# A change to a kernel

A Trainium2 kernel in raw Bass. Each change is traced through the code before it is run; then its result is given, and at the end why.

## The inputs

From the reference program:

~~~python
D_MODEL = 1024
BATCH = 1
SEQ = 256
DEPTH = 1
D_MIX = D_MODEL
D_CONV = D_MIX // 2
CONV_GROUPS = 8
CONV_GROUP_DIM = D_CONV // CONV_GROUPS
CONV_WIDTH = 3
GDN_HEADS = 4
GDN_HEAD_DIM = (D_MIX - D_CONV) // GDN_HEADS
GDN_WIDTH = GDN_HEADS * GDN_HEAD_DIM
GDN_CONV_WIDTH = 4
GDN_CHUNK = 64
D_FF = 2816
NORM_EPS = 1e-6
D_IN_PROJ = 3 * D_CONV + 4 * GDN_WIDTH + 2 * GDN_HEADS
CONV_DIM = 1024
CONV_KERNEL = 31
N_HEADS = 8
QK_NOPE_DIM = 128
QK_ROPE_DIM = 64
V_HEAD_DIM = 128
Q_LORA_RANK = 384
KV_LORA_RANK = 256
ROPE_THETA = 10000.0
Q_BLOCK = 128
D_FF_2 = 4 * D_MODEL
N_BRANCHES = 2
EPS = 1e-6
IN_WIDTHS = (2 * CONV_DIM, Q_LORA_RANK, KV_LORA_RANK, QK_ROPE_DIM, N_BRANCHES * D_MODEL)
IN_DIM = sum(IN_WIDTHS)
IN_SPLIT = tuple(int(v) for v in np.cumsum(IN_WIDTHS)[:-1])
_drawn_inputs = setup_inputs
def setup_inputs(seed=0):
    out = dict(first_inputs(seed))
    for name, value in second_inputs(seed + 1).items():
        if name != "x":
            out[name + "_2"] = value
    return out
def setup_inputs(seed=0):
    import zlib
    import numpy as np
    out = dict(_drawn_inputs(seed))
    spreads = {}
    factors = {'gdn_A_log': 3.783,
     'gdn_dt_bias': 8.0,
     'gdn_out_norm': 3.848,
     'ffn2_norm': 3.378,
     'b_ada_2': 3.886,
     'g_pre_mix_2': 7.503,
     'g_post_mix_2': 8.0,
     'g_pre_mlp_2': 8.0,
     'g_post_mlp_2': 8.0,
     'conv_b_2': 52.902,
     'conv_norm_g_2': 7.974,
     'conv_norm_b_2': 64.0,
     'q_norm_g_2': 8.0,
     'kv_norm_g_2': 8.0}
    for name, (base, spread) in spreads.items():
        noise = np.random.default_rng([zlib.crc32(name.encode()), seed]).standard_normal(out[name].shape)
        drawn = base * np.exp(spread * noise) if base else spread * noise
        out[name] = __import__('jax').numpy.asarray(drawn.astype(out[name].dtype))
    for name, factor in factors.items():
        out[name] = (out[name] * factor).astype(out[name].dtype)
    return out
~~~

## The kernel

This version passes the check below. Parts that the changes do not touch are left out, as marked.

~~~python
from contextlib import ExitStack
import numpy as np
import concourse.bass as bass
from concourse import mybir
F32 = mybir.dt.float32
F32R = mybir.dt.float32r
BF16 = mybir.dt.bfloat16
I32 = mybir.dt.int32
ACT = mybir.ActivationFunctionType
ALU = mybir.AluOpType
AX_X = mybir.AxisListType.X
P = 128
T = 256
D = 1024
KT = D // P
# ... lines 16 to 19 left out
HEADS = 4
DH = 128
CH = 128
UNITS = HEADS * (T // CH)
LEVELS = 7
MIX_COLS = 3592
TAPS = 31
PAD = TAPS - 1
NH = 8
NOPE = 128
ROPE = 64
Q_LAT = 384
# ... lines 32 to 39 stand in the diff
ATT_SCALE = float((NOPE + ROPE) ** -0.5)
SLOTS = 3
SLAB = 2048
ADA_TILES = 6 * KT
ADA_STEPS = ADA_TILES // 2
ADA_MIX = 4
_at = 0
C = {}
for _name, _width in (("ident", P), ("ones", P), ("eps", 1), ("inv_freq", 1), ("qk_scale", 1), ("swap", P),
                      ("causal", 3 * P), ("upper", P), ("levels", LEVELS * P), ("row_of", 64), ("grp_row_of", 32),
                      ("row_sel", 8 * P), ("grp_sel", 4 * P), ("restart", T)):
    C[_name] = _at
# ... lines 52 to 65 left out
STAGE_ROWS = tuple(_rows)
def constants():
    t = np.zeros((P, N_CONST), np.float32)
    p = np.arange(P)
    def put(name, a):
        t[:a.shape[0], C[name]:C[name] + a.shape[1]] = a
    put("ident", np.eye(P))
    put("ones", np.ones((P, P)))
    swap = np.zeros((P, P))
# ... lines 75 to 86 left out
    diag = np.where(p[:, None] >= p[None, :], 0.0, -1e30)
    put("causal", np.concatenate([diag, np.zeros((P, P)), diag], 1))
    row_of = np.zeros((P, 8, 8))
# ... lines 90 to 92 left out
    grp = np.zeros((P, 4, 8))
    sel = np.zeros((8, 4, P))
# ... lines 95 to 101 left out
    rs = np.zeros((8, 8, P))
# ... lines 103 to 105 left out
    restart = np.ones((8, T))
    restart[:, ::CH] = 0
    put("restart", restart)
    freq = 1.0 / np.power(np.float32(10000.0), np.arange(0, ROPE, 2, dtype=np.float32) / np.float32(ROPE)).astype(np.float32)
    put("inv_freq", freq.astype(np.float32)[p % (ROPE // 2)][:, None])
    put("eps", np.full((P, 1), EPS))
    qk = np.ones((8, 1))
# ... lines 113 to 115 left out
def slab_plan():
# ... lines 117 to 126 left out
    plan.extend([("glu", n) for n in range(8)] + [("lat", n) for n in range(3)])
# ... lines 128 to 130 left out
    for phase in ("attn_out", "conv_out", "w_out"):
        plan.extend([(phase, n) for n in range(4)])
# ... lines 133 to 137 left out
SEQUENCES = {
# ... lines 139 to 149 left out
    "resid_ready": (("x_in", 4), ("ffn1_resid", 4), ("mix_resid", 4), ("ffn2_resid", 4), ("x3", 4), ("x4", 4)),
# ... lines 151 to 163 left out
PLAN = slab_plan()
SLAB_OF = {entry: s for s, entry in enumerate(PLAN)}
FIRST = {}
# ... lines 167 to 174 left out
def slab_dmas(s):
    phase, step = PLAN[s]
    if phase == "mix" and step == MIX_AB:
        return 2
    if phase == "lat" and step == 2:
        return 3
    return {"uq": 3, "ukv": 2}.get(phase, 1)
def landed(s):
    return 16 * sum(slab_dmas(n) for n in range(s % SLOTS, s + 1, SLOTS))
def two_pi():
    c1 = 6.28125
    c2 = float((np.float32(2 * np.pi - c1).view(np.uint32) & np.uint32(0xFFFFF000)).view(np.float32))
    return c1, c2, float(np.float32(2 * np.pi - c1 - c2))
# ... lines 188 to 193 left out
    def sync(self):
        self.engine.wait_ge(self.semaphore, self.n)
def slab_floats(s):
    phase, step = PLAN[s]
    if phase == "mix" and step == MIX_AB:
        return KT * P
    if phase == "uq":
        return 3 * 512
    return SLAB
def two_blocks(nc, a):
    with ExitStack() as ctx:
# ... lines 205 to 226 left out
        hid = sb("hid", [P, 4, 2 * T])
# ... lines 228 to 235 left out
        work2 = sb("work2", [P, 13560])
# ... lines 237 to 239 left out
        tap_mem = tiles(pt_mem[:, 6 * P:6 * P + 2 * T], 2)
        ps = [ctx.enter_context(nc.psum_tensor(f"ps{i}", [P, 512], F32)) for i in range(8)]
        def const(name, width, rows=P):
            return con[0:rows, C[name]:C[name] + width]
        ident, ones = const("ident", P), const("ones", P)
        eps = const("eps", 1)
# ... lines 246 to 251 left out
        def pair(ap):
            return ap.rearrange("p (m t) -> p m t", m=2)
        def spread(ap, n):
            return ap.unsqueeze(1).to_broadcast([ap.shape[0], n, ap.shape[1]])
# ... lines 256 to 290 left out
        small = tiles(hid[0:8, :, :].rearrange("p n t -> p (n t)"), 8)
        b_mat = w_sq[:, 0:1024]
        UW = T + PAD
        upad = tiles(w2(KT * UW), KT)
# ... lines 295 to 302 left out
        w_v = w2(2048)
        v = tiles(w_v, 2)
        kr_raw = w2(T)
        kr = w2(T)
        cosines = w2(T)
        sines = w2(T)
        stage = tiles(lt_mat[:, 0:512], 4)
        lat = tiles(w_v[:, 0:5 * T], 5)
        lat_sq = tiles(w_qr[:, 0:5 * T], 5)
        v_sq = tiles(w_v, KT)
        ln_squares = tiles(w_qr, KT)
        upad_out = w_qr.rearrange("p (a n) -> p a n", a=2)
        score = [hid[:, n, 0:3 * P] for n in range(2)]
        prob = [hid[:, 2 + n, 0:3 * P] for n in range(2)]
# ... lines 317 to 320 left out
        def S(name):
            name = SHARED.get(name, (name, 0))[0]
            if name not in named:
                named[name] = sem("s_" + name)
            return named[name]
        def at(name, count):
            return S(name), count + SHARED.get(name, (name, 0))[1]
# ... lines 328 to 330 left out
        taken = sem("taken")
# ... lines 332 to 341 left out
        def _(sp):
# ... lines 343 to 345 left out
            def free(s):
                if not isinstance(s, int) or s >= SLOTS:
                    sp.wait_ge(low_done, s - SLOTS + 1)
            def wide(s, slot_of, w, c0):
                free(s)
                sp.dma_start(slot(slot_of, KT), rows[w][:, :, bass.ds(c0, 256)]).then_inc(slot_loaded[slot_of % SLOTS], 16)
            def deep(s, slot_of, w, step):
                free(s)
                sp.dma_start(slot(slot_of, 2), rows[w][:, bass.ds(step * 2, 2), :]).then_inc(slot_loaded[slot_of % SLOTS], 16)
            def modulation(step):
                if not isinstance(step, int) or step:
                    sp.wait_ge(*at("ada_free", step))
                sp.dma_start(ada_raw[:, :, :], rows["w_ada_2"][:, :, bass.ds(step * 256, 256)]).then_inc(S("ada_loaded"), 16)
            def ffn(name, w_in, w_out, start):
# ... lines 360 to 368 left out
                with sp.Fori(0, FF_STEPS - start) as i:
# ... lines 370 to 376 left out
            sp.dma_start(sq.rearrange("p (a b) t -> p a (b t)", a=2), x_rows).then_inc(S("x_loaded"), 16)
            ffn("ffn1", "ffn1_w_in", "ffn1_w_out", 2)
            for n, c0 in enumerate(MIX_COL):
                s = FIRST["mix"] + n
                if n == MIX_AB:
                    free(s)
                    dst = raw[:, s % SLOTS, 0:KT * P].rearrange("p (k m) -> p k m", k=KT)
                    for m, c in ((0, 3584), (32, 3588)):
                        sp.dma_start(dst[:, :, m:m + HEADS], rows["w_mix_in"][:, :, c:c + HEADS])\
                            .then_inc(slot_loaded[s % SLOTS], 16)
                else:
                    wide(s, s, "w_mix_in", c0)
                if n % 4 == 3:
                    modulation(FF_STEPS - 1 + n // 4)
            modulation(FF_STEPS - 1 + 3)
            for n in range(4):
                wide(FIRST["mix_out"] + n, FIRST["mix_out"] + n, "w_mix_out", 256 * n)
            ffn("ffn2", "ffn2_w_in", "ffn2_w_out", 2)
            uq = rows["w_uq_2"].rearrange("p k (h c) -> p k h c", c=NOPE + ROPE)
            ukv = rows["w_ukv_2"].rearrange("p k (h c) -> p k h c", c=2 * P)
            column = {"gate_b": ("w_in_2", 3776), "gate_a": ("w_in_2", 2752), "attn_out": ("w_attn_out_2", 0),
# ... lines 398 to 406 stand in the diff
                    w, c0 = column[phase]
                    wide(s, s, w, c0 + 256 * n)
                elif phase == "lat" and n < 2:
                    wide(s, s, "w_in_2", gq + 256 * n)
                elif phase == "lat":
                    free(s)
                    for m, c, width in ((0, gq + 512, 128), (128, gq + 640, ROPE), (192, gq + 640, ROPE)):
                        sp.dma_start(slot(s, KT)[:, :, m:m + width], rows["w_in_2"][:, :, c:c + width])\
                            .then_inc(slot_loaded[s % SLOTS], 16)
                elif phase == "uq":
                    free(s)
                    for k in range(3):
                        dst = slot(s, 3)[:, k, :]
                        if n < 2:
                            dst, src = dst.rearrange("p (h c) -> p h c", h=4), uq[:, k, 4 * n:4 * n + 4, 0:NOPE]
                        else:
                            dst, src = dst.rearrange("p (h c) -> p h c", h=NH), uq[:, k, :, NOPE:NOPE + ROPE]
                        sp.dma_start(dst, src).then_inc(slot_loaded[s % SLOTS], 16)
                else:
                    free(s)
                    for k in range(2):
                        dst = slot(s, 2)[:, k, :].rearrange("p (h c) -> p h c", h=NH)
                        sp.dma_start(dst, ukv[:, k, :, n * P:(n + 1) * P]).then_inc(slot_loaded[s % SLOTS], 16)
            s0 = FIRST["mlp_in"]
            wide(s0, s0, "w_mlp_in_2", 0)
            with sp.Fori(0, (MLP_STEPS - 1) // SLOTS) as i:
# ... lines 433 to 437 left out
            for n, (half, tk) in enumerate(OUT_ORDER):
                sp.wait_ge(*at("out_ready", n + 1))
                sp.dma_start(out_rows[:, tk, half * 512:(half + 1) * 512], upad_out[:, tk, half * 512:(half + 1) * 512])\
                    .then_inc(S("stored"), 16)
            sp.wait_ge(*at("stored", 64))
        @block.gpsimd
        def _(pool):
            ps_ = Steps(pool, s_pstep)
# ... lines 446 to 448 left out
            def modulation(step):
                flat = ada_raw[:, :, :].rearrange("p k m -> p (k m)")
                pool.wait_ge(*at("ada_loaded", step * 16 + 16))
                pool.tensor_tensor(ada_raw[:, :, :], ada_raw[:, :, :], c_act[:, :].unsqueeze(2).to_broadcast([P, KT, 256]),
                                   ALU.mult).then_inc(S("ada_part"), 1)
                pool.wait_ge(*at("ada_part", step * 3 + 1))
                pool.tensor_tensor(flat[:, 0:1024], flat[:, 0:1024], flat[:, 1024:2048], ALU.add).then_inc(S("ada_part"), 1)
                pool.wait_ge(*at("ada_part", step * 3 + 2))
                pool.tensor_tensor(flat[:, 0:512], flat[:, 0:512], flat[:, 512:1024], ALU.add).then_inc(S("ada_part"), 1)
                pool.wait_ge(*at("ada_part", step * 3 + 3))
                if not isinstance(step, int) or step:
                    pool.wait_ge(*at("ada_taken", step))
                pool.tensor_tensor(ada_sum[:, :], flat[:, 0:256], flat[:, 256:512], ALU.add).then_inc(S("ada_free"), 1)
            def squares(n, ready, dst):
                for b in range(4):
                    pool.wait_ge(*at(ready, b + 1))
                    pool.tensor_tensor(dst[:, 2 * b:2 * b + 2, :], resid[:, 2 * b:2 * b + 2, :], resid[:, 2 * b:2 * b + 2, :],
# ... lines 466 to 477 left out
            ps_(pool.tensor_tensor(body, body, cc[:, :, :], ALU.mult))
            ps_.sync()
            for k in range(3):
                for t in range(4):
                    dst = cc if k == 0 else g_row
                    ins = pool.tensor_scalar(dst[:, t, :], mpad[:, t, k:k + T], col("conv_short_w", 4 * k + t), 0.0, ALU.mult,
                                             ALU.add)
                ps_(ins)
                ps_.sync()
                if k:
                    ps_(pool.tensor_tensor(cc[:, :, :], cc[:, :, :], g_row[:, :, :], ALU.add))
                    ps_.sync()
            pool.tensor_tensor(cc[:, :, :], cc[:, :, :], cb[:, :, :], ALU.mult).then_inc(S("short_y"), 1)
            pool.wait_ge(*at("short_y", 1))
            pool.tensor_tensor(sq[:, 4:8, :], cc[:, :, :], cc[:, :, :], ALU.mult).then_inc(S("short_sq"), 1)
            modulation(FF_STEPS + 2)
            squares("n3", "mix_resid", sq)
            with pool.Fori(0, FF_STEPS - 1) as i:
                modulation(i + (FF_STEPS - 1 + ADA_MIX))
# ... lines 497 to 502 stand in the diff
                for k in range(TAPS):
                    for n, t in enumerate(group):
                        if k == 0:
                            ins = pool.tensor_scalar(conv[:, t, :], upad[:, t, 0:T], tap(0, t), col("conv_b_2", t), ALU.mult,
                                                     ALU.add)
                        else:
                            ins = pool.tensor_scalar(tap_mem[:, n, :], upad[:, t, k:k + T], tap(k, t), 0.0, ALU.mult, ALU.add)
                    ps_(ins)
                    ps_.sync()
                    if k:
                        ins = pool.tensor_tensor(sums, sums, tap_mem[:, :, :], ALU.add)
                        if k < TAPS - 1:
                            ps_(ins)
                            ps_.sync()
                        else:
                            ins.then_inc(S("long_conv"), 1)
        @block.scalar
        def _(act):
# ... lines 521 to 536 left out
            def root(n, src, dst, width):
                act.wait_ge(*at(n + "_stat", 1))
                act.activation(dst, src, ACT.Sqrt, scale=1.0 / width, bias=eps[0:dst.shape[0], :]).then_inc(S(n + "_std"), 1)
            def ffn(name):
                s0 = FIRST[name + "_gate"]
                def silu(count):
                    act.wait_ge(*at(name + "_gate", count))
                    act.activation(hid[:, 1, :], hid[:, 0, :], ACT.Silu).then_inc(S(name + "_silu"), 1)
                def round_hidden(count):
                    act.wait_ge(*at(name + "_h", count))
                    act.activation(fh[:, :, :], pair(hid[:, 3, :]), ACT.Copy).then_inc(S(name + "_fh"), 1)
# ... lines 548 to 567 left out
            for name, (g, r) in VECS.items():
                src = a[name]
                if name == "conv_short_w" or name == "gdn_conv_w":
                    src = src[0].rearrange("k (t p) -> (k t) p", p=P)
                elif name == "final_norm":
                    src = src.rearrange("(t p) -> t p", p=P)
                elif name == "gdn_out_norm":
                    src = src
                else:
                    src = src.rearrange("a (t p) -> (a t) p", p=P)
                act.dma_start(stage[r:r + src.shape[0], g, :], src).then_inc(S(f"vec{g}_loaded"), 16)
# ... lines 579 to 620 left out
            for n in range(2):
                act.wait_ge(*at("g_spread", n + 1))
                act.activation(g_row[:, 2 * n:2 * n + 2, :], pair(ps[n][:, :]), ACT.Copy).then_inc(S("g_row"), 1)
# ... lines 624 to 638 left out
            for u in range(UNITS):
                dst = k_dec[:, u * P:(u + 1) * P] if u < 4 else k_be[:, (u - 4) * P:(u - 3) * P]
                scale = cols[:, 20 + u:21 + u] if u < 4 else cols[:, 28 + u - 4:29 + u - 4]
                act.activation(dst, ps[2 + u // 4][:, (u % 4) * P:(u % 4 + 1) * P], ACT.Copy, scale=scale)\
# ... lines 643 to 676 left out
            for t in range(KT):
                act.wait_ge(*at("ffn2_resid", t // 2 + 1))
                act.activation(qn[:, t, :], resid[:, t, :], ACT.Square, scale=col("final_norm", t)).then_inc(S("fg_sq"), 1)
            root("f", ps[6][:, 0:T], std[:, :], D)
            act.wait_ge(*at("m2", 1))
            act.activation(kr, kr_raw, ACT.Sqrt, scale=1.0 / D, bias=eps).then_inc(S("g_std"), 1)
            for t in range(KT):
                act.wait_ge(*at("h_f", t + 1))
                act.activation(xh[:, t, :], kn[:, t, :], ACT.Identity, bias=ada[:, t:t + 1]).then_inc(S("h_xh"), 1)
            for n in range(4):
                s = FIRST["glu"] + 2 * n
                cast(s + 3)
                act.wait_ge(taken, s + 2)
                if n:
                    act.wait_ge(*at("glu", n))
                act.activation(hid[:, 0, :], ps[5 + 2 * (n % 2)][:, :], ACT.Sigmoid).then_inc(S("glu_sig"), 1)
                cast(s + 4)
            s = FIRST["lat"]
            for n in range(3):
                cast(s + n + 3)
                act.wait_ge(taken, s + n + 1)
                bank = ps[4 + n % 2]
                if n < 2:
                    act.activation(lat[:, 2 * n:2 * n + 2, :], pair(bank[:, :]), ACT.Copy).then_inc(S("lat"), 1)
                else:
                    act.activation(lat[:, 4, :], bank[:, 0:T], ACT.Copy).then_inc(S("lat"), 1)
                    act.activation(kr_raw, bank[:, T:2 * T], ACT.Copy).then_inc(S("lat"), 1)
            act.wait_ge(*at("lat", 4))
            act.activation(lat_sq, lat[:, :, :], ACT.Square).then_inc(S("lat_sq"), 1)
            def gate_logits(phase, n, bank):
                s = SLAB_OF[phase, n]
                cast(s + 3)
                act.wait_ge(taken, s + 1)
                act.activation(gate_mem[phase][:, 2 * n:2 * n + 2, :], pair(bank[:, :]), ACT.Copy).then_inc(S("logits"), 1)
            act.wait_ge(*at("angles", 1))
            act.activation(sines, sines, ACT.Sin).then_inc(S("rope_tables"), 1)
            act.activation(cosines, cosines, ACT.Sin).then_inc(S("rope_tables"), 1)
            gate_logits("gate_b", 0, ps[5])
            act.wait_ge(*at("lat_stat", 1))
            act.activation(hid[:, 0, 0:T], ps[6][:, 0:T], ACT.Sqrt, scale=1.0 / Q_LAT, bias=eps).then_inc(S("lat_std"), 1)
            act.activation(hid[:, 0, T:2 * T], ps[6][:, T:2 * T], ACT.Sqrt, scale=1.0 / KV_LAT, bias=eps).then_inc(S("lat_std"), 1)
            for t in range(5):
                act.wait_ge(*at("lat_n", 1))
                gain = col("q_norm_g_2", t) if t < 3 else col("kv_norm_g_2", t - 3)
                act.activation(yh[:, t, :], lat[:, t, :], ACT.Copy, scale=gain).then_inc(S("lat_yh"), 1)
            gate_logits("gate_b", 1, ps[4])
            for n in range(3):
                s = FIRST["uq"] + n
                cast(s + 3)
                act.wait_ge(taken, s + 1)
                dst = qn[:, 4 * n:4 * n + 4, :] if n < 2 else qr_raw[:, :, :]
                for b in range(2):
                    act.activation(dst[:, 2 * b:2 * b + 2, :], pair(ps[2 * n + b][:, :]), ACT.Copy).then_inc(S("q"), 1)
# ... lines 730 to 732 left out
            for b, bank in enumerate(KEY_BANKS):
                act.activation(kn[:, 2 * b:2 * b + 2, :], pair(ps[bank][:, :]), ACT.Copy).then_inc(S("k"), 1)
# ... lines 735 to 758 left out
            for h in range(NH + 2):
                if h in GATE_AT_HEAD:
                    gate_logits(*GATE_AT_HEAD[h], ps[6 + GATE_AT_HEAD[h][1] % 2])
# ... lines 762 to 790 left out
            for n in range(4):
                s = FIRST["w_out"] + n
                act.wait_ge(taken, s + 1)
                act.activation(conv[:, 2 * n:2 * n + 2, :], pair(ps[4 + n % 2][:, :]), ACT.Copy).then_inc(S("y"), 1)
# ... lines 795 to 808 left out
            def square(count):
                act.wait_ge(*at("mlp_relu", count))
                act.activation(fh[:, :, :], pair(hid[:, 0, :]), ACT.Square).then_inc(S("mlp_fh"), 1)
# ... lines 812 to 829 left out
            for n in range(4):
                act.activation(v_sq[:, 2 * n:2 * n + 2, :], pair(ps[n][:, :]), ACT.Square).then_inc(S("z_sq"), 1)
# ... lines 832 to 837 left out
        def _(dve):
            st = Steps(dve, s_vstep)
            def sub(s):
                n = slab_floats(s)
                dve.wait_ge(high_done, s + 1)
                dve.tensor_tensor(wl[:, s % SLOTS, 0:n], raw[:, s % SLOTS, 0:n], wh[:, s % SLOTS, 0:n].bitcast(F32),
                                  ALU.subtract).then_inc(low_done, 1)
            def sub_in_loop(s, i, per):
                dve.wait_ge(high_done, i * per + (s + 1))
                dve.tensor_tensor(wl[:, s % SLOTS, :], raw[:, s % SLOTS, :], wh[:, s % SLOTS, :].bitcast(F32),
                                  ALU.subtract).then_inc(low_done, 1)
            def norm_in(n, gain):
                for t in range(KT):
                    dve.wait_ge(*at(n + "_xh", t + 1))
                    dve.scalar_tensor_tensor(xl[:, t, :], resid[:, t, :], col(gain, t), xh[:, t, :].bitcast(F32),
                                             ALU.mult, ALU.subtract).then_inc(S(n + "_xl"), 1)
            def inverse(n, dst, src):
                dve.wait_ge(*at(n + "_std", 1))
                dve.reciprocal(dst, src).then_inc(S(n + "_rstd"), 1)
                dve.wait_ge(*at(n + "_rstd", 1))
            def scaled(dst, bank, r=rstd):
                return dve.tensor_tensor(dst, pair(bank[:, :]), spread(r[:, :], 2), ALU.mult)
            def ffn(name, n):
                s0 = FIRST[name + "_gate"]
                def gate(s, count):
                    dve.wait_ge(taken, s + 1)
                    scaled(pair(hid[:, 0, :]), ps[4]).then_inc(S(name + "_gate"), 1)
                def up(s, count):
                    dve.wait_ge(taken, s + 1)
                    scaled(pair(hid[:, 2, :]), ps[5]).then_inc(S(name + "_up"), 1)
                def hidden(count):
                    dve.wait_ge(*at(name + "_silu", count))
                    dve.wait_ge(*at(name + "_up", count))
                    dve.tensor_tensor(hid[:, 3, :], hid[:, 1, :], hid[:, 2, :], ALU.mult).then_inc(S(name + "_h"), 1)
                def rest(count):
                    dve.wait_ge(*at(name + "_fh", count))
                    dve.tensor_tensor(fl[:, :, :], pair(hid[:, 3, :]), fh[:, :, :].bitcast(F32), ALU.subtract)\
# ... lines 875 to 877 left out
                sub(s0 + 3)
                up(s0 + 1, 1)
                sub(s0 + 4)
# ... lines 881 to 893 left out
                for b in range(4):
                    dve.scalar_tensor_tensor(resid[:, 2 * b:2 * b + 2, :], pair(ps[b][:, :]), 0.5,
                                             resid[:, 2 * b:2 * b + 2, :], ALU.mult, ALU.add).then_inc(S(name + "_resid"), 1)
                if name == "ffn2":
                    sub(s + 3)
            dve.wait_ge(*at("x_turned", 4))
            for b in range(4):
                dve.tensor_copy(resid[:, 2 * b:2 * b + 2, :], pair(ps[4 + b][:, :])).then_inc(S("x_in"), 1)
# ... lines 902 to 906 left out
            for s in range(SLOTS):
                sub(s)
            dve.wait_ge(*at("vec_turned", 2))
            for g in range(1, 4):
                ins = dve.tensor_copy(vec[:, g, 0:STAGE_ROWS[g]], ps[1][:, g * P:g * P + STAGE_ROWS[g]])
            ins.then_inc(S("vec"), 1)
# ... lines 913 to 915 left out
            sub(FIRST["mix"] + 2)
# ... lines 917 to 920 left out
            def evac(n, dst):
                dve.wait_ge(taken, s0 + n + 1)
                scaled(dst, ps[4 + n % 2]).then_inc(S("mix_evac"), 1)
                dve.wait_ge(*at("mix_evac", n + 1))
            for n in range(6):
                evac(n, qkvp[:, 2 * n:2 * n + 2, 3:3 + T])
                for k in range(4):
                    for t in (2 * n, 2 * n + 1):
                        if k == 0:
                            ins = dve.tensor_scalar(qkv[:, t, :], qkvp[:, t, 0:T], col("gdn_conv_w", t), None, ALU.mult)
                        else:
                            ins = dve.scalar_tensor_tensor(qkv[:, t, :], qkvp[:, t, k:k + T], col("gdn_conv_w", 12 * k + t),
                                                           qkv[:, t, :], ALU.mult, ALU.add)
                        if k == 3:
                            ins.then_inc(S("conv4_done"), 1)
                    if k < 3:
                        st(ins)
                        st.sync()
                sub(s0 + n + 3)
# ... lines 940 to 944 left out
            dve.tensor_scalar(small[0:4, 0, :], small[0:4, 0, :], a_log[:, 1:2], None, ALU.add).then_inc(S("mix_evac"), 1)
# ... lines 946 to 949 left out
            dve.tensor_scalar(small[0:8, 7, :], small[0:8, 7, :], const("qk_scale", 1, 8), None, ALU.mult).then_inc(S("qk_row"), 1)
            sub(s0 + MIX_AB + 3)
            dve.wait_ge(*at("ab_exp", 1))
            dve.tensor_scalar(small[0:4, 3, :], small[0:4, 2, :], 1.0, None, ALU.add).then_inc(S("ab_one"), 1)
            evac(7, cc[:, 0:2, :])
            dve.wait_ge(*at("ab_ln", 1))
            st(dve.tensor_scalar(small[0:4, 3, :], small[0:4, 3, :], 1.0, None, ALU.subtract))
# ... lines 957 to 959 left out
            dve.tensor_tensor(small[0:4, 4, :], small[0:4, 4, :], small[0:4, 1, :], ALU.add)
            st(dve.tensor_tensor(small[0:4, 3, :], small[0:4, 3, :], small[0:4, 1, :], ALU.add))
# ... lines 962 to 968 left out
            st(dve.scalar_tensor_tensor(small[0:4, 4, :], small[0:4, 0, :], 0.0, small[0:4, 4, :], ALU.max, ALU.add))
# ... lines 970 to 972 left out
            dve.tensor_tensor_scan(g_cum[0:4, :], const("restart", T, 4), small[0:4, 4, :], 0.0, ALU.mult, ALU.add)\
                .then_inc(S("g_cum"), 1)
            sub(s0 + 7 + 3)
            dve.wait_ge(*at("qk_spread", 4))
            for b in range(4):
                dve.tensor_tensor(qkv[:, 2 * b:2 * b + 2, :], qkv[:, 2 * b:2 * b + 2, :], pair(ps[b][:, :]), ALU.mult)\
                    .then_inc(S("qk_n"), 1)
            evac(8, cc[:, 2:4, :])
            sub(s0 + 8 + 3)
            for b in range(2):
                dve.wait_ge(*at("b_spread", b + 1))
                dve.tensor_tensor(kb[:, 2 * b:2 * b + 2, :], k_n[:, 2 * b:2 * b + 2, :], pair(ps[2 + b][:, :]), ALU.mult)\
# ... lines 985 to 990 left out
            for u in range(UNITS):
                c, h = u // HEADS, u % HEADS
                ins = dve.tensor_scalar(dt_mat[:, u * P:(u + 1) * P], g_row[:, h, c * CH:(c + 1) * CH], cols[:, u:u + 1], 0.0,
                                        ALU.subtract, ALU.min)
            st(ins)
            dve.tensor_tensor(cols[:, 24:28], g_row[:, :, CH - 1], cols[:, 0:4], ALU.subtract).then_inc(S("dt_diff"), 1)
            sub(s0 + 9 + 3)
# ... lines 998 to 1007 left out
            st(dve.tensor_tensor(tiles(dt_mat, UNITS), tiles(dt_mat, UNITS), spread(const("upper", P), UNITS), ALU.mult))
            sub(s0 + 10 + 3)
            st.sync()
            for b in range(2):
                dve.wait_ge(*at("at_mm", b + 1))
                ins = dve.tensor_tensor(at_mat[:, b * 512:(b + 1) * 512], ps[b][:, :], dt_mat[:, b * 512:(b + 1) * 512], ALU.mult)
            ins.then_inc(S("at_done"), 1)
# ... lines 1015 to 1018 left out
            sub(s0 + 11 + 3)
# ... lines 1020 to 1025 left out
            def level(i, last=False):
# ... lines 1027 to 1032 left out
                for b in range(2):
                    for n, m in enumerate((t_mat, tt_mat)):
                        dve.wait_ge(*at("inv_y", i * 4 + (2 * b + n + 1)))
                        dve.tensor_tensor(m[:, b * 512:(b + 1) * 512], m[:, b * 512:(b + 1) * 512], ps[2 + b + 2 * n][:, :],
                                          ALU.subtract).then_inc(S("inv_t"), 1)
            between_halves(con[:, C["levels"]:C["levels"] + P])
            evac(12, cb[:, 2:4, :])
            sub(s0 + 12 + 3)
# ... lines 1041 to 1049 left out
            sub(s0 + 13 + 3)
            for b in range(2):
                dve.wait_ge(*at("short_spread", b + 1))
                bank = ps[(6, 0)[b]]
                for t in (2 * b, 2 * b + 1):
                    ins = dve.scalar_tensor_tensor(cb[:, t, :], cc[:, t, :], col("conv_out_norm", t),
                                                   bank[:, (t % 2) * T:(t % 2 + 1) * T], ALU.mult, ALU.mult)
                ins.then_inc(S("short_out"), 1)
            evac(14, gz[:, 2:4, :])
            sub(s0 + 14 + 3)
            for b in range(2):
                dve.wait_ge(*at("mo_xh", b + 1))
                dve.tensor_tensor(xl[:, 2 * b:2 * b + 2, :], cb[:, 2 * b:2 * b + 2, :], xh[:, 2 * b:2 * b + 2, :].bitcast(F32),
                                  ALU.subtract).then_inc(S("mo_xl"), 1)
            inverse("o", small[0:8, 7, :], small[0:8, 6, :])
            dve.wait_ge(*at("gz_silu", 2))
            for b in range(2):
                dve.wait_ge(*at("o_spread", b + 1))
                st(dve.scalar_tensor_tensor(o_t[:, 2 * b:2 * b + 2, :], o_t[:, 2 * b:2 * b + 2, :], col("gdn_out_norm", 0),
                                            pair(ps[b][:, :]), ALU.mult, ALU.mult))
# ... lines 1070 to 1072 left out
            for b in range(2):
                dve.wait_ge(*at("mo_xh", b + 3))
                dve.tensor_tensor(xl[:, 4 + 2 * b:6 + 2 * b, :], o_t[:, 2 * b:2 * b + 2, :],
                                  xh[:, 4 + 2 * b:6 + 2 * b, :].bitcast(F32), ALU.subtract).then_inc(S("mo_xl"), 1)
            for n in range(4):
                s = FIRST["mix_out"] + n
                dve.wait_ge(taken, s + 1)
                dve.tensor_tensor(resid[:, 2 * n:2 * n + 2, :], pair(ps[4 + n % 2][:, :]), resid[:, 2 * n:2 * n + 2, :],
                                  ALU.add).then_inc(S("mix_resid"), 1)
                sub(s + 3)
# ... lines 1083 to 1085 left out
            dve.wait_ge(*at("ffn2_resid", 4))
            for t in range(KT):
                dve.wait_ge(*at("ffn2_resid", t // 2 + 1))
# ... lines 1089 to 1092 left out
            dve.wait_ge(*at("ada_taken", ADA_STEPS))
            g, r = VECS["b_ada_2"]
            st(dve.tensor_tensor(ada[:, :], ps[7][:, 0:ADA_TILES], vec[:, g, r:r + ADA_TILES], ALU.add))
# ... lines 1096 to 1099 left out
            dve.scalar_tensor_tensor(mods[:, 0, :], ada[:, 8:16], 1.0, vecs("g_pre_mix_2"), ALU.add, ALU.mult)
            dve.tensor_tensor(mods[:, 1, :], ada[:, 16:24], vecs("g_post_mix_2"), ALU.mult)
            dve.scalar_tensor_tensor(mods[:, 2, :], ada[:, 32:40], 1.0, vecs("g_pre_mlp_2"), ALU.add, ALU.mult)
# ... lines 1103 to 1109 left out
            inverse("g", hid[:, 0, 0:T], kr)
            st(dve.tensor_tensor(hid[:, 0, 0:T], hid[:, 0, 0:T], rstd[:, :], ALU.mult))
            st.sync()
            dve.wait_ge(*at("x2_scaled", KT))
            for n in range(KT + 2):
                if n < KT:
                    dve.scalar_tensor_tensor(kn[:, n, :], resid[:, n, :], mods[:, 0, n:n + 1], hid[:, 0, 0:T], ALU.mult,
                                             ALU.mult).then_inc(S("h_f"), 1)
                t = n - 2
                if t < 0:
                    continue
                dve.wait_ge(*at("h_xh", t + 1))
                dve.scalar_tensor_tensor(xl[:, t, :], kn[:, t, :], ada[:, t:t + 1], xh[:, t, :].bitcast(F32), ALU.add,
# ... lines 1123 to 1171 stand in the diff
                        else:
                            ins = dve.scalar_tensor_tensor(conv[:, t, :], upad[:, t, k:k + T], tap(k, t), conv[:, t, :],
# ... lines 1174 to 1179 stand in the diff
            sub(SLAB_OF["gate_b", 0] + 3)
            convolve(2)
            dve.wait_ge(*at("lat_std", 2))
            st(dve.reciprocal(hid[:, 1, :], hid[:, 0, :]))
            st.sync()
            st(dve.tensor_tensor(lat[:, 0:3, :], lat[:, 0:3, :], spread(hid[:, 1, 0:T], 3), ALU.mult))
            dve.tensor_tensor(lat[:, 3:5, :], lat[:, 3:5, :], spread(hid[:, 1, T:2 * T], 2), ALU.mult).then_inc(S("lat_n"), 1)
            dve.wait_ge(*at("lat_n", 1))
            for t in range(5):
                gain = col("q_norm_g_2", t) if t < 3 else col("kv_norm_g_2", t - 3)
                dve.wait_ge(*at("lat_yh", t + 1))
                dve.scalar_tensor_tensor(yl[:, t, :], lat[:, t, :], gain, yh[:, t, :].bitcast(F32), ALU.mult, ALU.subtract)\
                    .then_inc(S("lat_yl"), 1)
            dve.wait_ge(*at("rope_tables", 2))
            dve.wait_ge(*at("kr_swap", 1))
            dve.wait_ge(*at("lat", 4))
            st(dve.tensor_tensor(kr, kr_raw, cosines, ALU.mult))
            st(dve.tensor_tensor(hid[:, 2, 0:T], ps[7][:, 0:T], sines, ALU.mult))
            st.sync()
            dve.tensor_tensor(kr, kr, hid[:, 2, 0:T], ALU.add).then_inc(S("kr"), 1)
            sub(SLAB_OF["gate_b", 1] + 3)
            for n in range(3):
                sub(FIRST["uq"] + n + 3)
                convolve(2)
            sub(FIRST["ukv"] + 3)
            dve.wait_ge(*at("q", 6))
            st(dve.tensor_tensor(qr[:, :, :], qr_raw[:, :, :], spread(cosines, 4), ALU.mult))
            for b in range(2):
                dve.wait_ge(*at("q_swap", b + 1))
                st(dve.tensor_tensor(pair(hid[:, 2 + b, :]), pair(ps[2 + b][:, :]), spread(sines, 2), ALU.mult))
            st.sync()
            dve.tensor_tensor(qr[:, :, :], qr[:, :, :], tiles(hid[:, 2:4, :].rearrange("p a t -> p (a t)"), 4), ALU.add)\
                .then_inc(S("qr"), 1)
            sub(FIRST["ukv"] + 4)
            def attn_max(h):
                c = 8 * (h % 2)
                dve.wait_ge(*at("att_s", h + 1))
                st(dve.tensor_tensor(score[h % 2], ps[h % 2][:, 0:3 * P], const("causal", 3 * P), ALU.add))
# ... lines 1218 to 1231 left out
            def attn_rest(h):
                dve.wait_ge(*at("o_yh", h + 1))
                dve.tensor_tensor(yl[:, h, :], ps[4 + h % 2][:, 0:T], yh[:, h, :].bitcast(F32), ALU.subtract)\
                    .then_inc(S("o_yl"), 1)
            def centre():
                dve.wait_ge(*at("ln_mean", 1))
                st(dve.tensor_scalar(rstd[:, :], ps[0][:, 0:T], 1.0 / D, None, ALU.mult))
                st.sync()
                for b in range(4):
                    dve.tensor_tensor(conv[:, 2 * b:2 * b + 2, :], conv[:, 2 * b:2 * b + 2, :], spread(rstd[:, :], 2),
                                      ALU.subtract).then_inc(S("ln_cen"), 1)
            attn_max(0)
            for h in range(NH + 3):
                if h + 1 < NH:
                    attn_max(h + 1)
                if h < NH:
                    attn_norm(h)
# ... lines 1249 to 1257 stand in the diff
                    centre()
                if h in GATE_AT_HEAD:
                    sub(SLAB_OF[GATE_AT_HEAD[h]] + 3)
            def mix_b(n):
                dve.wait_ge(taken, FIRST["attn_out"] + n + 1)
                dve.wait_ge(*at("gates", 2))
                dve.tensor_tensor(kn[:, 2 * n:2 * n + 2, :], pair(ps[4 + n % 2][:, :]), gate_mem["gate_b"][:, 2 * n:2 * n + 2, :],
                                  ALU.mult).then_inc(S("mixed_b"), 1)
            s = FIRST["attn_out"]
            mix_b(0)
            sub(s + 3)
# ... lines 1269 to 1274 left out
            sub(s + 4)
            mix_b(2)
            for t in range(KT):
                dve.wait_ge(*at("c_xh", t + 1))
                dve.tensor_tensor(xl[:, t, :], conv[:, t, :], xh[:, t, :].bitcast(F32), ALU.subtract).then_inc(S("c_xl"), 1)
                if t == 3:
                    sub(s + 5)
                if t == 5:
                    mix_b(3)
            sub(s + 6)
            def low_mixed(n):
                dve.wait_ge(*at("w_yh", n + 1))
                dve.tensor_tensor(yl[:, 2 * n:2 * n + 2, :], kn[:, 2 * n:2 * n + 2, :], yh[:, 2 * n:2 * n + 2, :].bitcast(F32),
                                  ALU.subtract).then_inc(S("w_yl"), 1)
            for n in range(4):
                s = FIRST["conv_out"] + n
                dve.wait_ge(taken, s + 1)
                st(dve.tensor_tensor(pair(hid[:, n, :]), pair(ps[4 + n % 2][:, :]), gate_mem["gate_a"][:, 2 * n:2 * n + 2, :],
# ... lines 1293 to 1295 left out
                dve.tensor_tensor(kn[:, 2 * n:2 * n + 2, :], kn[:, 2 * n:2 * n + 2, :], pair(hid[:, n, :]), ALU.add)\
                    .then_inc(S("mixed"), 1)
                if n < 3:
                    sub(s + 3)
                dve.wait_ge(*at("mixed", n + 1))
                low_mixed(n)
            sub(FIRST["conv_out"] + 3 + 3)
            for n in range(3):
                sub(FIRST["w_out"] + n + 3)
            def add_normed(tag, src, gain):
                for b in range(4):
                    for t in (2 * b, 2 * b + 1):
                        ins = dve.scalar_tensor_tensor(qn[:, t, :], src(t), mods[:, gain, t:t + 1], rstd[:, :], ALU.mult, ALU.mult)
                    st(ins)
                    st.sync()
                    dve.tensor_tensor(resid[:, 2 * b:2 * b + 2, :], resid[:, 2 * b:2 * b + 2, :], qn[:, 2 * b:2 * b + 2, :],
                                      ALU.add).then_inc(S(tag), 1)
# ... lines 1313 to 1316 left out
            for n in range(KT + 2):
# ... lines 1318 to 1324 left out
                dve.scalar_tensor_tensor(xl[:, t, :], qn[:, t, :], ada[:, 24 + t:25 + t], xh[:, t, :].bitcast(F32), ALU.add,
                                         ALU.subtract).then_inc(S("h2_xl"), 1)
            sub(FIRST["w_out"] + 3 + 3)
            s0 = FIRST["mlp_in"]
            def relu(s):
                dve.wait_ge(taken, s + 1)
                dve.tensor_scalar(hid[:, 0, :], ps[4][:, :], 0.0, None, ALU.max).then_inc(S("mlp_relu"), 1)
            def rest(count):
                dve.wait_ge(*at("mlp_relu", count))
                dve.tensor_tensor(hid[:, 1, :], hid[:, 0, :], hid[:, 0, :], ALU.mult).then_inc(S("mlp_sq"), 1)
                dve.wait_ge(*at("mlp_sq", count))
                dve.wait_ge(*at("mlp_fh", count))
                dve.tensor_tensor(fl[:, :, :], pair(hid[:, 1, :]), fh[:, :, :].bitcast(F32), ALU.subtract)\
                    .then_inc(S("mlp_fl"), 1)
            relu(s0)
            sub(s0 + 3)
# ... lines 1341 to 1348 left out
            for k in range(MLP_STEPS - SLOTS, MLP_STEPS):
                s = s0 + 2 * k - 1
                relu(s)
                if s + 3 < N_SLABS:
                    sub(s + 3)
                rest(k + 1)
                if s + 4 < N_SLABS:
                    sub(s + 4)
# ... lines 1357 to 1359 left out
        def _(pe):
# ... lines 1361 to 1387 left out
            def column_sums(n, src, k_tiles, out, ready, signal=True, by_pair=False):
                pe.wait_ge(*at(*ready))
                for k in range(k_tiles):
                    if by_pair and k % 2 == 0 and k:
                        pe.wait_ge(*at(ready[0], ready[1] + k // 2))
                    mm = pe.matmul(out, ones, src(k), start=(k == 0), stop=(k == k_tiles - 1), skip_group_check=True)
# ... lines 1394 to 1397 left out
            def modulate(step):
                pe.wait_ge(*at("ada_free", step + 1))
                for m in range(2):
                    mm = pe.matmul(ps[7][:, bass.ds(step * 2 + m, 1)], ada_sum[:, m * P:(m + 1) * P], ones[:, 0:1], start=True,
                                   stop=True, skip_group_check=True)
                mm.then_inc(S("ada_taken"), 1)
# ... lines 1404 to 1455 left out
            def row_sums(n, name, tile_of, count, bank, ready):
                pe.wait_ge(*at(*ready))
                sel = const(name, 8 * count).rearrange("p (t r) -> p t r", r=8)
# ... lines 1459 to 1462 left out
            def spread_rows(n, name, src, count, k_rows, banks):
                sel = const(name, P * count, k_rows).rearrange("p (t m) -> p t m", m=P)
                for t in range(count):
                    mm = pe.matmul(ps[banks[t // 2]][:, (t % 2) * T:(t % 2 + 1) * T], sel[:, t, :], src,
# ... lines 1467 to 1478 left out
            def turn_units(name, src):
                for u in range(UNITS):
                    mm = pe.transpose(unit(ps[2 + u // 4], u % 4), chan(src, u), ident)
# ... lines 1482 to 1495 left out
            for q, src in enumerate((g_cum, beta_row)):
                for c in range(2):
                    pe.transpose(ps[6][:, 8 * q + 4 * c:8 * q + 4 * c + 4], src[0:4, c * CH:(c + 1) * CH], ident[0:4, 0:4])\
# ... lines 1499 to 1571 left out
            for n in range(4):
                s = FIRST["glu"] + 2 * n
                if n >= 2:
                    pe.wait_ge(*at("glu", n - 1))
                wide(s, ps[4 + 2 * (n % 2)], xh, xl, "h_xl" if n == 0 else None, one)
                wide(s + 1, ps[5 + 2 * (n % 2)], xh, xl)
            s = FIRST["lat"]
            pe.wait_ge(*at("glu", 3))
            for n in range(3):
                if n == 2:
                    pe.wait_ge(*at("lat", 1))
                wide(s + n, ps[4 + n % 2], xh, xl)
            pe.wait_ge(*at("lat", 2))
            wide(SLAB_OF["gate_b", 0], ps[5], xh, xl)
            pe.wait_ge(*at("glu", 4))
# ... lines 1587 to 1592 left out
            pe.wait_ge(*at("lat", 4))
# ... lines 1594 to 1625 left out
            for b in range(2):
                pe.matmul(pair(ps[2 + b][:, :]), swap, qr_raw[:, 2 * b:2 * b + 2, :], start=True, stop=True).then_inc(S("q_swap"), 1)
# ... lines 1628 to 1748 left out
~~~

## The check

Each version is built for the chip and then run in the instruction-level simulator with its race detector on. The run must end, and the outputs must be finite and agree with the reference within bounds. A version can fail by a data race, a semaphore race, a deadlock, NaN or inf, wrong values, a read of memory that it has not written, or a refusal by the build. The simulator fills memory that was never written with NaN and refuses most reads of bytes that still belong to an earlier tile.

## Change 1, to the kernel above

~~~diff
--- before.py
+++ after.py
@@ -32,8 +32,8 @@
 KV_LAT = 256
 D_MLP = 4096
 MLP_STEPS = D_MLP // 256
-POOL_TILES = ((0, 1), (2, 3))
-DVE_TILES = (4, 5, 6, 7)
+POOL_TILES = ((0, 1), (6, 7))
+DVE_TILES = ((2, 3), (4, 5))
 GATE_AT_HEAD = {0: ("gate_b", 2), 1: ("gate_b", 3), 2: ("gate_a", 0), 4: ("gate_a", 1), 6: ("gate_a", 2), 8: ("gate_a", 3)}
 N_VEC_0 = 8
 N_VEC = 21
@@ -398,9 +398,6 @@
                       "conv_out": ("w_conv_out_2", 0), "w_out": ("w_out_2", 0)}
             for s in range(FIRST["glu"], FIRST["mlp_in"]):
                 phase, n = PLAN[s]
-                if (phase, n) == ("lat", 0):
-                    sp.wait_ge(*at("ffn2_resid", 4))
-                    sp.dma_start(cosines.bitcast(I32), a["positions_2"].to_broadcast([P, T])).then_inc(S("pos_loaded"), 16)
                 if phase == "glu":
                     wide(s, s, "w_in_2", 1024 * (n % 2) + 256 * (n // 2))
                 elif phase in column:
@@ -497,6 +494,34 @@
             squares("f", "ffn2_resid", kn)
             pool.wait_ge(*at("ffn2_resid", 4))
             pool.memset(upad[:, :, 0:PAD], 0.0).then_inc(S("upads"), 1)
+            pool.dma_start(cosines.bitcast(I32), a["positions_2"].to_broadcast([P, T])).then_inc(S("pos_loaded"), 16)
+            c1, c2, c3 = two_pi()
+            magic = 12582912.0
+            lim = 3.1415925
+            ang, turns, part = tap_mem[:, 0, :], tap_mem[:, 1, :], w_v[:, 0:T]
+            def step(ins):
+                ps_(ins)
+                ps_.sync()
+            pool.wait_ge(*at("pos_loaded", 16))
+            pool.wait_ge(*at("ada_taken", ADA_STEPS))
+            step(pool.tensor_copy(ang, cosines.bitcast(I32)))
+            step(pool.tensor_scalar(ang, ang, const("inv_freq", 1), 0.0, ALU.mult, ALU.add))
+            for dst, quarter, shift in ((sines, 0.0, 0.0), (cosines, 0.25, float(np.float32(np.pi / 2)))):
+                step(pool.tensor_scalar(turns, ang, float(np.float32(1 / (2 * np.pi))), quarter, ALU.mult, ALU.add))
+                step(pool.tensor_scalar(turns, turns, magic, 0.0, ALU.add, ALU.add))
+                step(pool.tensor_scalar(turns, turns, -magic, 0.0, ALU.add, ALU.add))
+                src = ang
+                for c in (c1, c2, c3):
+                    step(pool.tensor_scalar(part, turns, -c, 0.0, ALU.mult, ALU.add))
+                    step(pool.tensor_tensor(dst, part, src, ALU.add))
+                    src = dst
+                step(pool.tensor_scalar(dst, dst, shift, lim, ALU.add, ALU.min))
+                ins = pool.tensor_scalar(dst, dst, -lim, 0.0, ALU.max, ALU.add)
+                if quarter:
+                    ins.then_inc(S("angles"), 1)
+                else:
+                    step(ins)
+            pool.wait_ge(*at("angles", 1))
             for group in POOL_TILES:
                 pool.wait_ge(*at("glu", group[-1] // 2 + 1))
                 sums = conv[:, group[0]:group[-1] + 1, :]
@@ -1123,49 +1148,11 @@
                                          ALU.subtract).then_inc(S("h_xl"), 1)
             st(dve.tensor_tensor(resid[:, :, :], resid[:, :, :], spread(rstd[:, :], KT), ALU.mult))
             dve.wait_ge(*at("upads", 1))
-            for n in range(4):
-                s = FIRST["glu"] + 2 * n
-                sub(s + 3)
-                dve.wait_ge(*at("glu_sig", n + 1))
-                dve.tensor_tensor(upad[:, 2 * n:2 * n + 2, PAD:PAD + T], pair(ps[4 + 2 * (n % 2)][:, :]), pair(hid[:, 0, :]), ALU.mult)\
-                    .then_inc(S("glu"), 1)
-                sub(s + 4)
-            dve.wait_ge(*at("glu", 4))
-            dve.wait_ge(*at("pos_loaded", 16))
-            c1, c2, c3 = two_pi()
-            magic = 12582912.0
-            lim = 3.1415925
-            ang, turns = hid[:, 1, 0:T], hid[:, 1, T:2 * T]
-            st(dve.tensor_copy(ang, cosines.bitcast(I32)))
-            st.sync()
-            st(dve.tensor_scalar(ang, ang, const("inv_freq", 1), None, ALU.mult))
-            st.sync()
-            for dst, quarter, shift in ((sines, 0.0, 0.0), (cosines, 0.25, float(np.float32(np.pi / 2)))):
-                st(dve.tensor_scalar(turns, ang, float(np.float32(1 / (2 * np.pi))), quarter, ALU.mult, ALU.add))
-                st.sync()
-                st(dve.tensor_scalar(turns, turns, magic, None, ALU.add))
-                st.sync()
-                st(dve.tensor_scalar(turns, turns, magic, None, ALU.subtract))
-                st.sync()
-                src = ang
-                for c in (c1, c2, c3):
-                    st(dve.scalar_tensor_tensor(dst, turns, -c, src, ALU.mult, ALU.add))
-                    st.sync()
-                    src = dst
-                st(dve.tensor_scalar(dst, dst, shift, lim, ALU.add, ALU.min))
-                st.sync()
-                ins = dve.tensor_scalar(dst, dst, -lim, None, ALU.max)
-                if quarter:
-                    ins.then_inc(S("angles"), 1)
-                else:
-                    st(ins)
-            taps_left = list(range(TAPS))
+            taps_left = [(group, k) for group in DVE_TILES for k in range(TAPS)]
             def convolve(n):
-                for _ in range(n):
-                    if not taps_left:
-                        return
-                    k = taps_left.pop(0)
-                    for t in DVE_TILES:
+                for _ in range(min(n, len(taps_left))):
+                    group, k = taps_left.pop(0)
+                    for t in group:
                         if k == 0:
                             ins = dve.tensor_scalar(conv[:, t, :], upad[:, t, 0:T], tap(0, t), col("conv_b_2", t),
                                                     ALU.mult, ALU.add)
@@ -1174,6 +1161,17 @@
                                                            ALU.mult, ALU.add)
                     st(ins)
                     st.sync()
+            for n in range(4):
+                s = FIRST["glu"] + 2 * n
+                sub(s + 3)
+                dve.wait_ge(*at("glu_sig", n + 1))
+                dve.tensor_tensor(upad[:, 2 * n:2 * n + 2, PAD:PAD + T], pair(ps[4 + 2 * (n % 2)][:, :]), pair(hid[:, 0, :]),
+                                  ALU.mult).then_inc(S("glu"), 1)
+                if n >= 2:
+                    dve.wait_ge(*at("glu", n))
+                    convolve(3)
+                sub(s + 4)
+            dve.wait_ge(*at("glu", 4))
             for n in range(3):
                 sub(FIRST["lat"] + n + 3)
                 convolve(2)
@@ -1249,9 +1247,9 @@
                 if h >= 3:
                     attn_rest(h - 3)
                 if h < NH - 1:
-                    convolve(2)
+                    convolve(5 if h in GATE_AT_HEAD else 7)
                 if h == NH - 1:
-                    convolve(TAPS)
+                    convolve(2 * TAPS)
                     dve.wait_ge(*at("long_conv", len(POOL_TILES)))
                     dve.tensor_copy(att_col[:, 0:1], att_col[:, 0:1]).then_inc(S("conv_done"), 1)
                 if h == NH + 1:
~~~

### Trace

1. The diff, hunk by hunk.
- Constants: `POOL_TILES` becomes ((0,1),(6,7)). `DVE_TILES` becomes two pairs, (2,3) and (4,5).
- SP: the wait on `ffn2_resid` 4 and the DMA of positions into `cosines` leave the slab loop.
- Pool: after `upads` it issues that DMA, waits on `pos_loaded` 16 and `ada_taken`, and builds the angle tables in `ang`/`turns` (`tap_mem`), `part` (`w_v[:, 0:T]`), `sines` and `cosines`. It increments `angles` and waits on it.
- DVE: the angle code that used `hid[:, 1, :]` is gone. `convolve` now walks (group, tap) pairs.
- DVE: the glu loop follows `convolve`, with `convolve(3)` at n = 2 and 3.
- DVE: the attention loop takes 5 or 7 taps per head and drains with `2 * TAPS`.

2. Constants. The Pool wait is `at("glu", group[-1] // 2 + 1)`. Group (0,1) gives 1 and group (6,7) gives 4. The glu step n = 3 writes `upad[:, 6:8, PAD:PAD+T]` and brings the count to 4, so that wait covers the data. `sums` is `conv[:, 6:8, :]`, two tiles, matching the two tiles of `tap_mem`. `long_conv` still receives one increment per group, and DVE waits for `len(POOL_TILES)` = 2. Tiles 0,1 and 6,7 on Pool plus 2,3 and 4,5 on DVE make all eight, with none written twice.

3. Position DMA. Are the `cosines` bytes free at the new place? The removed SP wait was `ffn2_resid` 4. Pool has `pool.wait_ge(*at("ffn2_resid", 4))` just before the memset and the DMA, so the same condition holds. `cosines.bitcast(I32)` with an I32 source, as the bitcast suggests, is no cast, and the Pool queue may issue plain DMAs. The DMA posts 16 in all, and the wait is for 16, so the data has landed when `tensor_copy` reads it. The map `SEQUENCES`, which could put `pos_loaded` or `angles` on a shared semaphore, is mostly left out; nothing can be said about that.

4. Pool arithmetic. `ang` is read from `cosines` first. In trip one, `dst = sines`: turns = ang/2π, plus magic, minus magic. Then for c1, `part = -c1*turns` and `sines = part + ang`; for c2 and c3, `sines = part + sines`. The `step(...)` wrapper puts a wait after each one. Trip two, with `dst = cosines`, starts again from `ang`, which is untouched because `turns` and `part` are separate buffers. The positions in `cosines` are dead by then. Splitting the multiply-add adds at most one rounding per term, which is small. The last instruction of trip one is stepped, and that of trip two increments `angles`. The operands are all SBUF, legal for GpSimd. Values look right.

5. `tap_mem` as scratch. The first convolution writes `tap_mem` at k = 1. Before that Pool waits on `angles` 1, which follows the last read of `turns` and `ang`. The definition of `pt_mem` stands in a left-out line; the `ada_taken` wait seems meant for earlier users of its bytes.

6. `part = w_v[:, 0:T]`. Who else touches these bytes at this time? `lat = tiles(w_v[:, 0:5 * T], 5)`, so `lat[:, 0, :]` is w_v columns 0 to 255, exactly `part`. ScalarE writes it in the lat loop at n = 0: `act.activation(lat[:, 2 * n:2 * n + 2, :], pair(bank[:, :]), ACT.Copy)`, columns 0 to 511.
Is that write ordered after Pool's last access to `part`, the sixth multiply and its add? From the glu loop on, ScalarE's waits before it are `taken, s + n + 1` and, inside the glu loop, `taken` and `glu`, besides whatever `cast` waits for. Its `act.wait_ge(*at("angles", 1))` comes only after the three lat trips and `lat_sq`.

7. Indirect orders into that ScalarE write.
- `taken` comes from PE. PE's printed waits before lat n = 0 are `h_xl`, `glu` up to 3, and the slab's own readiness inside `wide`. None comes from Pool's angle code.
- DVE's `glu` increments wait on `upads` 1 before the loop and on `glu_sig`. `upads` is incremented by the memset, which precedes the whole angle sequence.
- DVE's `sub` waits on `high_done`, from the casts.
- SP's `free` waits on `low_done`, from DVE. SP no longer has anything to do with the positions.
- DVE formerly waited on `pos_loaded`, and that wait is removed. It would not have ordered the computing anyway.
- Pool's next signal after `upads` that another engine could wait on is `angles`, whose printed consumer on ScalarE comes too late.
No chain leads from Pool's `part` accesses to the `lat` write. In the other direction, Pool waits for nothing from the lat phase before touching `part`. The two are concurrent.

8. Does timing close it? Pool runs 24 short instructions of 256 elements, while PE must go through eight glu slabs, so Pool most likely finishes first and values would be right. The order is not enforced by any semaphore, however. The Trainium skill's architecture page says that engines run in parallel and synchronize only through semaphores. A race detector looking at ordering reports write against read/write on w_v columns 0 to 255.

9. DVE placement of taps. At n = 2, the wait on `glu` 2 precedes `convolve(3)` on tiles 2,3, which the n = 1 step wrote. At n = 3, the wait is 3 and taps 3 to 5 of the same pair run. Tiles 4,5 start only after `glu` 4. Count: 6 in glu, 6 in lat, 2 after gate_b, 6 in uq = 20. Heads 0,1,2,4,6 take 25 and heads 3,5 take 14, giving 59. Head 7 drains the remaining 3, for 62 = 2·31. The final tap of each group is stepped, and `st.sync()` covers it before `conv_done`.

10. Deadlock check. Pool's `ada_taken` wait depends on PE modulation steps, all of whose Pool halves precede it on the queue. Of Pool's signals, DVE's glu loop needs only `upads`, issued before. `angles` is reached without waiting for `glu`, so no cycle appears.

11. Weighing. The arithmetic, counts and new groups hold. The fault is the scratch tile `part`, which shares bytes with `lat[:, 0, :]`, while ScalarE waits on `angles` only after it has filled `lat`. It exists on every schedule as an unordered pair, and no wrong value is needed for it to be reported. Only an ordering wait in left-out helpers could close it. The expected result is a data race between GpSimd and ScalarE.

Verdict before the run: it fails with a data race (chance of passing: 12 in 100).

### Result

The version failed with a data race.

~~~text
RaceCondition: Single-core race (core 0)
WRITE(work2) without proper synchronization with prior op READ(work2) which is Pool instruction #163, but this WRITE is only synchronized with Pool instructions through #140.
Prior Instruction I-597 :  PL TensorTensor wait:S[pool_step]>=27 out=[dt.float32@work2_set+13040:[[13560, 128], [1, 256]]] in=[dt.float32@work2_set+10480:[[13560, 128], [1, 256]], dt.float32@work2_set+13040:[[13560, 128], [1, 256]]] op=AluOpType.add  update:S[pool_step]++1
Current Instruction I-1318 : ACT Activation wait:S[taken]>=94 out=[dt.float32@work2_set+10480:[[13560, 128], [1, 512]]] in=[dt.float32@ps4_set:[[512, 128], [1, 512]], 0, 1, 0] func=ActivationFunctionType.Copy  update:S[s_lat]++1
~~~

## Trying a fix

Steps 6 and 7 found this. Pool's I-597 reads `part` at `work2` 10480 and adds into `cosines` at 13040; ScalarE's I-1318 writes `lat[:, 0:2, :]` at 10480, waiting only on `taken` 94. The first `lat` write needs `angles` 1 beforehand, keeping proven scratch bytes.

~~~diff
--- before.py
+++ after.py
@@ -721,4 +721,6 @@
                 cast(s + n + 3)
                 act.wait_ge(taken, s + n + 1)
+                if n == 0:
+                    act.wait_ge(*at("angles", 1))
                 bank = ps[4 + n % 2]
                 if n < 2:
~~~

`angles` rises on Pool's last angle instruction, after every stepped access to `part`, so the wait puts all `lat` writes behind them. Pool reaches it without waiting for `glu` or `lat`, so no printed cycle appears. The later wait stays harmless. The remaining risk is a fault hidden behind this one: the left-out `SEQUENCES` may chain `angles` or `pos_loaded` with names that the change reordered, or the moved convolutions may collide elsewhere. No printed line shows either. Chance of passing: 77 in 100.

The patched version passed the check.

The run confirms that one ordering wait before the first `lat` copy ends the reported race with no deadlock; the patched version was not run on a chip. The patch cures the fault. It gives up the overlap of the three `lat` copies with Pool's angle code. "Proven scratch bytes" is false: the failing run had reported those bytes, and nothing had proven them. Another place to mend is `part`, given a buffer that `lat` does not share.

## Why change 1 failed

The rule is in the Trainium skill's architecture page: engines synchronize only through semaphores. A wait placed for the result need not protect the scratch: here it stands after the `lat` writes. The kernel before change 1 kept its angle scratch in `hid[:, 1, :]` on DVE, so `lat` shared nothing with it. A chip is exposed too: an early copy could corrupt `sines`, `cosines` or `lat`. No run shows whether timing hides it.

The trace in hindsight. The trace's forecast was right, and steps 6 and 7 decided it. One false phrase is in step 7: "Pool's next signal after `upads` that another engine could wait on is `angles`". The Pool-issued DMA raises `pos_loaded` first; its only printed waiter is Pool, so the conclusion stands. The 24 angle instructions and 62 taps recount correctly.

Step 8's "Pool most likely finishes first" is a guess that no run on a chip shows. Steps 5 and 10 lean on left-out lines. The message settles that no hidden wait in `cast` orders the pair. The patched version supports the counts and the absence of a deadlock in the simulator.

To carry over. When work moves to another engine with new scratch, list every view of the scratch's bytes. Check that each access through another view is ordered, directly or through other engines, either before the first scratch write or after the last scratch use. A wait placed for the result may come too late.
